# A change to a kernel

A Trainium2 kernel in raw Bass. Each change is traced through the code before it is run; then its result is given, and at the end why.

## The inputs

From the reference program:

~~~python
D_MODEL = 1024
BATCH = 1
SEQ = 1024
DEPTH = 2
MEM_LEN = 256
A_HEADS = 8
A_HEAD_DIM = 64
IDX_HEADS = 4
IDX_DIM = 64
TOPK_MAX = 256
B_HEADS = 4
B_QK_DIM = 64
B_V_DIM = 2 * B_QK_DIM
MIX_WIDTH = A_HEADS * A_HEAD_DIM + B_HEADS * B_V_DIM
MEM_HEADS = 4
MEM_HEAD_DIM = D_MODEL // MEM_HEADS
D_FF = 2816
CONV_WIDTH = 3
ROPE_THETA = 500000.0
ROPE_FRACTION = 4
Q_BLOCK = 128
EPS = 1e-6
SPLITS = (A_HEADS * A_HEAD_DIM, A_HEAD_DIM, A_HEAD_DIM,
          IDX_HEADS * IDX_DIM, IDX_DIM, IDX_HEADS,
          2 * B_HEADS * B_QK_DIM, 2 * B_HEADS * B_QK_DIM, B_HEADS * B_V_DIM)
IN_WIDTH = sum(SPLITS)
kernel_name = 'hybrid_dsa_diffattn_convglu_trunk'
_drawn_inputs = setup_inputs
def setup_inputs(seed: int = 0) -> dict:
    key = jax.random.key(seed)
    ks = jax.random.split(key, 24)
    f32 = jnp.float32
    def nrm(k, shape, scale):
        return jax.random.normal(k, shape, f32) * scale
    def gain(k, shape):
        return 1.0 + 0.02 * jax.random.normal(k, shape, f32)
    offset = jax.random.randint(ks[2], (BATCH, 1), 0, 1024, dtype=jnp.int32)
    positions = offset + jnp.arange(SEQ, dtype=jnp.int32)[None, :]
    return {
        'x': nrm(ks[0], (BATCH, SEQ, D_MODEL), 1.0),
        'mem': nrm(ks[1], (BATCH, MEM_LEN, D_MODEL), 1.0),
        'positions': positions,
        'mix_norm_g': gain(ks[3], (DEPTH, D_MODEL)),
        'w_in': nrm(ks[4], (DEPTH, D_MODEL, IN_WIDTH), D_MODEL ** -0.5),
        'lambda_q1': nrm(ks[5], (DEPTH, B_QK_DIM), 0.1),
        'lambda_k1': nrm(ks[6], (DEPTH, B_QK_DIM), 0.1),
        'lambda_q2': nrm(ks[7], (DEPTH, B_QK_DIM), 0.1),
        'lambda_k2': nrm(ks[8], (DEPTH, B_QK_DIM), 0.1),
        'diff_norm_g': gain(ks[9], (DEPTH, B_V_DIM)),
        'w_out': nrm(ks[10], (DEPTH, MIX_WIDTH, D_MODEL), MIX_WIDTH ** -0.5),
        'mem_attn_norm_g': gain(ks[11], (DEPTH, D_MODEL)),
        'mem_norm_g': gain(ks[12], (DEPTH, D_MODEL)),
        'w_q_mem': nrm(ks[13], (DEPTH, D_MODEL, D_MODEL), D_MODEL ** -0.5),
        'w_kv_mem': nrm(ks[14], (DEPTH, D_MODEL, 2 * D_MODEL), D_MODEL ** -0.5),
        'w_o_mem': nrm(ks[15], (DEPTH, D_MODEL, D_MODEL), D_MODEL ** -0.5),
        'ffn_norm_g': gain(ks[16], (DEPTH, D_MODEL)),
        'w_gate_up': nrm(ks[17], (DEPTH, D_MODEL, 2 * D_FF), D_MODEL ** -0.5),
        'conv_w': nrm(ks[18], (DEPTH, CONV_WIDTH, D_FF), CONV_WIDTH ** -0.5),
        'conv_b': nrm(ks[19], (DEPTH, D_FF), 0.02),
        'w_down': nrm(ks[20], (DEPTH, D_FF, D_MODEL), D_FF ** -0.5),
        'final_norm_g': gain(ks[21], (D_MODEL,)),
    }
def setup_inputs(seed=0):
    import zlib
    import numpy as np
    out = dict(_drawn_inputs(seed))
    spreads = {}
    factors = {'diff_norm_g': 3.555,
     'mem_attn_norm_g': 8.0,
     'mem_norm_g': 8.0,
     'ffn_norm_g': 3.036,
     'conv_b': 4.238,
     'final_norm_g': 2.742}
    for name, (base, spread) in spreads.items():
        noise = np.random.default_rng([zlib.crc32(name.encode()), seed]).standard_normal(out[name].shape)
        drawn = base * np.exp(spread * noise) if base else spread * noise
        out[name] = __import__('jax').numpy.asarray(drawn.astype(out[name].dtype))
    for name, factor in factors.items():
        out[name] = (out[name] * factor).astype(out[name].dtype)
    return out
~~~

## The kernel

This version passes the check below. Parts that the changes do not touch are left out, as marked.

~~~python
from contextlib import ExitStack
import math
import numpy as np
import concourse.bass as bass
from concourse import mybir
DEPTH, T, D, MEM, F = 2, 1024, 1024, 256, 2816
P = 128
KC = D // P
NB = T // P
HALF = 512
A_HEADS, DH, I_HEADS, B_HEADS = 8, 64, 4, 4
TOPK = 256
EPS = 1e-6
NEG = -1.0e30
FG = [4, 8, 5, 5]
NF = F // P
SEL = [qb for qb in range(NB) if (qb + 1) * P > TOPK]
SO = [P * qb * (qb + 1) // 2 for qb in range(NB)]
SC_W = P * NB * (NB + 1) // 2
HALF_ROT, REST = 8, 48
W_RA, W_RB, W_IQ, W_VA, W_KA = 14 * HALF_ROT, 16 * HALF_ROT, 5 * REST, DH + I_HEADS + REST, DH + I_HEADS
R_RA1, R_RA2, R_IQ = 0, W_RA, 2 * W_RA
R_VA = R_IQ + W_IQ
R_KB = R_VA + W_VA
R_RB1 = R_KB + 8 * REST
R_RB2 = R_RB1 + W_RB
R_QB = R_RB2 + W_RB
R_QA = R_QB + 8 * REST
C_VB = R_QA + 8 * REST
IN_W = C_VB + B_HEADS * P
G_MIX, G_MQ, G_MK, G_FF, G_DIFF = 0, 8, 16, 24, 32
G_CB, G_CW, G_LAM = 33, 33 + NF, 33 + 4 * NF
# ... lines 33 to 50 left out
UNITS = weight_units()
# ... lines 52 to 72 left out
def parts(n):
    kind, _, kc, _ = UNITS[n]
    return [range(0, kc // 2), range(kc // 2, kc)] if kind in ("out", "km", "vm") else [range(kc)]
def splits(n, part=-1):
# ... lines 77 to 79 left out
TILES = [n for n in range(N_PROJ) if UNITS[n][0] != "vb"]
TILE_ROW = {}
# ... lines 82 to 86 left out
def section_tiles(n):
    return TILES.index(n) + 1
TILES_OF = {m: [r for r, n in enumerate(TILES) if section(n) == m] for m in range(N_PROJ + 1)}
VW_AFTER = U_AT["kb", 0]
I_BLOCKS = {U_AT["kb", 0]: [7, 6], U_AT["kb", 1]: [5, 4], U_AT["kb", 2]: [3, 2]}
I_LAST = U_AT["kb", 2]
ROUNDS = {n: 2 for n in range(I_LAST + 2, N_PROJ)}
# ... lines 94 to 99 stand in the diff
    for u in range(len(steps) + 3):
        if u < len(steps):
            ev += [("S", *steps[u], 0), ("S", *steps[u], 1)]
        if u >= 3:
            ev.append(("V", *steps[u - 3]))
        if 2 <= u < len(steps) + 2:
            ev.append(("T", *steps[u - 2]))
    return ev
def a_units():
    return [(qb, g) for qb in reversed(range(NB)) for g in range(2)]
def layer_jobs():
    j = []
    for n in range(N_PROJ):
        kind, i, _, _ = UNITS[n]
        if kind != "vb":
            j.append(("unit", n))
        elif i[1] == 0:
# ... lines 117 to 123 stand in the diff
        j += [("TM0", 0), ("TM0", 1)] * (n == U_AT["out", 1])
    for m in range(KC):
# ... lines 126 to 138 left out
def a_events():
    un = a_units()
    ev = []
    for v in range(len(un) + 2):
# ... lines 143 to 154 stand in the diff
JOBS = [(0, "X", tb) for tb in range(NB)] + [(l, *job) for l in range(DEPTH) for job in layer_jobs()]
JOBS += [(DEPTH - 1, "Y", 0), (DEPTH - 1, "ssqc", 3)] + [(DEPTH - 1, "Y", tb) for tb in range(1, NB)]
# ... lines 157 to 162 stand in the diff
def program(nc, x, mem, pos, cols, gfin, w_in, w_out, w_q, w_kv, w_o, w_gu, w_dn, ident_in, vecs_in, cmask_in, h_spill, qk_spill, v_spill, cs_spill, act_spill, out):
    f32, f32r, i32, i16, u16, u8, i8 = (mybir.dt.float32, mybir.dt.float32r, mybir.dt.int32, mybir.dt.int16, mybir.dt.uint16, mybir.dt.uint8, mybir.dt.int8)
    ALU, ACT, AX = mybir.AluOpType, mybir.ActivationFunctionType, mybir.AxisListType
    ctx = ExitStack()
    with ctx:
        base = (nc.sbuf_base + 63) // 64 * 64
        def at(name, shape, dt, off):
            return nc.alloc_sbuf_tensor_at(name, shape, dt, offset=base + off)
        KB = 1024
        XH, XL, RING, TAB, HB, AB = 0, 32 * KB, 64 * KB, 88 * KB, 96 * KB, 128 * KB
# ... lines 173 to 176 left out
        pt_a = at("pt_a", [P, 2, NB, HALF], f32, XH)
        p_a = at("p_a", [P, 2, 4, T], f32, XL)
# ... lines 179 to 194 left out
        v_pair = at("v_pair", [P, 2, T], f32, HB + 24 * KB)
        v_b = [v_pair[:, s, :] for s in range(2)]
        out_b = at("out_b", [P, B_HEADS, NB, P], f32, XH)
        pt_b = at("pt_b", [P, NB, HALF], f32, XH + 16 * KB)
        xmore = at("xmore", [P, 2, T], f32, XL + 24 * KB)
        off = [0]
        def ab(name, shape, dt=f32, start=None):
            if start is not None:
                off[0] = start
            w = int(np.prod(shape[1:]))
            t = at(name, shape, dt, AB + off[0] * 4)
            off[0] += w // 2 if dt in (i16, u16) else w
            assert off[0] <= AB_W, (name, off[0])
            return t
        score = ab("score", [P, SC_W], start=0)
        va = ab("va", [P, NB, DH])
        wi = ab("wi", [P, NB, I_HEADS])
        xb_at = off[0]
        xbuf = ab("xbuf", [P, 3, T])
        qa_at = off[0]
        q_a = ab("q_a", [P, A_HEADS, T], f32r)
# ... lines 216 to 218 left out
        y = [ab(f"y{i}", [P, T], start=xb_at if i == 0 else None) for i in range(2)]
# ... lines 220 to 224 left out
        k_high = ab("k_high", [P, sc_w], i16, start=off[0] - 64)
        cs_raw = ab("cs_raw", [P, 2, T], start=AB_W - 2 * T)
# ... lines 227 to 234 stand in the diff
        mem_tok = ab("mem_tok", [P, 2, D])
        vmf = ab("vmf", [P, KC, MEM])
# ... lines 237 to 271 left out
        ident, cmask = ident_r[:, :].bitcast(f32), cmask_r[:, :].bitcast(f32)
# ... lines 273 to 276 left out
        eps = cst("eps", [P, 1])
# ... lines 278 to 282 left out
        above = cst("above", [P, sum(qb + 1 for qb in BY_ACT) * P], u8)
# ... lines 284 to 293 left out
        cnt, ties_ok = cst("cnt", [P, nsel]), cst("ties_ok", [P, nsel])
        mxb, nbb, smb = (cst(n, [P, 2, 2]) for n in ("mxb", "nbb", "smb"))
        rcb = at("rcb", [P, B_HEADS * NB, 2], f32, TAB)
        ratio = cst("ratio", [P, 2])
        ssb, rsb = (at(n, [P, B_HEADS * NB], f32, TAB + KB * k) for k, n in ((1, "ssb"), (2, "rsb")))
        mxa, nba, sma, rca = (cst(n, [P, 2, 4]) for n in ("mxa", "nba", "sma", "rca"))
        qs, nqs = cst("qs", [P, NB]), cst("nqs", [P, NB])
        sq_junk = cst("sq_junk", [P, 4, P], u8)
# ... lines 302 to 305 left out
        thr = thr_i[:, :].bitcast(f32)
        ps = [ctx.enter_context(nc.psum_tensor(f"ps{s}", [P, T], f32)) for s in range(SETS)]
        sems = {}
        def sem(name):
            sems[name] = ctx.enter_context(nc.semaphore(name))
            return sems[name]
        const_dma, ident_dma, pos_dma, const_done, tab_step, out_dma = (
            sem(n) for n in ("const_dma", "ident_dma", "pos_dma", "const_done", "tab_step", "out_dma"))
        x_dma = [sem(f"x_dma{tb}") for tb in range(NB)]
        full = [sem(f"full{s}") for s in range(SETS)]
        drained = [sem(f"drained{s}") for s in range(SETS)]
# ... lines 317 to 332 stand in the diff
        gu_dma = [sem(f"gu_dma{k}") for k in range(2)]
        act_out = [sem(f"act_out{k}") for k in range(2)]
        act_in = [sem(f"act_in{k}") for k in range(KC)]
        NR = len(TILES)
        per_layer = {
# ... lines 338 to 351 stand in the diff
        def after(eng, s, n):
            v = now["layer"] * per_layer[s] + n
            if v > 0:
                eng.wait_ge(s, v)
        def name(job, l=None):
            return (now["layer"] if l is None else l,) + job
        def bank(job):
            return ps[J[name(job)] % SETS]
        def wait_full(eng, job, l=None):
            eng.wait_ge(full[J[name(job, l)] % SETS], J[name(job, l)] // SETS + 1)
        def wait_drained(eng, job, l=None):
            eng.wait_ge(drained[J[name(job, l)] % SETS], J[name(job, l)] // SETS + 1)
# ... lines 364 to 403 left out
        def full_of(job):
            return full[J[name(job)] % SETS]
        def drained_of(job):
            return drained[J[name(job)] % SETS]
        def rows_of(r):
            return slice(0, UNITS[TILES[r]][3])
        def source(r):
            kind, i, _, _ = UNITS[TILES[r]]
# ... lines 412 to 419 left out
        def exps(i):
            i %= 6
            return xbuf[:, i, :] if i < 3 else xmore[:, i - 3, :] if i < 5 else xlast[:, :]
        def by_vector(job):
            return job[1] >= 3 and job == a_transposes(job[1], job[2])[-1]
        def evacuate_ta(eng, job, v):
            _, qb, g, k = job
            nk = min(2, qb + 1 - k)
# ... lines 428 to 434 stand in the diff
        @block.sync
        def _(sp):
# ... lines 437 to 451 left out
            def load_queries(dst, first_rows, heads, done, t=slice(0, T)):
                for part in range(2):
                    load(dst, DH * part, part, first_rows, heads, done, t)
# ... lines 455 to 458 left out
            def load_index():
                after(sp, spill_dma, 16 * KC)
                after(sp, xlo_done, KC)
                sp.wait_ge(rstd_ready, NORMS * now["layer"] + 1)
                wait_spilled(4)
                rows, late = (R_RA1 + HALF_ROT, R_RA2 + HALF_ROT, R_IQ + REST), min(I_BLOCKS[VW_AFTER]) * P
                load_keys([k_idx[:, part:part + 1, :] for part in range(2)], (R_RA1, R_RA2, R_IQ), 1, idx_dma)
                load_queries(q_idx[:, :, :], rows, I_HEADS, idx_dma, slice(late, T))
                load_queries(q_idx[:, :, :], rows, I_HEADS, idx_rest, slice(SEL[0] * P, late))
            def load_head(h):
                k = h % 2
# ... lines 470 to 494 stand in the diff
            def load_pair(f):
                for tile, c0 in zip(gu_raw[f % 2], (P * f, F + P * f)):
# ... lines 497 to 523 left out
            for g in range(DEPTH * U):
# ... lines 525 to 528 left out
                if kind == "down":
                    grp, col = i
                    src = w_dn[l, F0[grp] * P:(F0[grp] + kc) * P, col * P:(col + 1) * P]
                elif kind == "vb":
                    src = w_in[l, kc * P * i[1]:kc * P * (i[1] + 1), C_VB + c * i[0]:C_VB + c * (i[0] + 1)]
                elif n < N_PROJ:
                    src = w_in[l, :, TILE_ROW[n]:TILE_ROW[n] + c]
# ... lines 536 to 581 left out
                    wait_spilled(section_tiles(U_AT["qb", 2]))
# ... lines 583 to 596 left out
        def _(pool):
# ... lines 598 to 609 left out
            def scale_up(f):
                wait_drained(pool, ("GU", f))
                nc.gpsimd.tensor_tensor(up[:, 0:HALF], up[:, 0:HALF], rstd_f[:, 0:HALF], ALU.mult).then_inc(scaled, 1)
# ... lines 613 to 619 left out
                nc.gpsimd.tensor_tensor(cv[:, f % 2, :], cv[:, f % 2, :], up[:, :], ALU.mult).then_inc(ga_done, 1)
# ... lines 621 to 629 stand in the diff
                for n in range(1, U + 1):
# ... lines 631 to 643 left out
        def _(act):
# ... lines 645 to 668 left out
            def root(i):
                job = ("ssq", i)
                wait_full(act, job)
                A(rstds[i][:, :], bank(job)[:, :], ACT.Ln, scale=1.0 / D, bias=eps[:, 0:1]).then_inc(drained_of(job), 1)
                wait_drained(act, job)
                A(rstds[i][:, :], rstds[i][:, :], ACT.Exp, scale=-0.5).then_inc(rstd_ready, 1)
            def root_columns(i):
                job, r = ("ssqc", i), now["layer"] + i // NORMS
                wait_full(act, job)
                A(rcol_l[:, :], bank(job)[:, 0:NB], ACT.Ln, scale=1.0 / D, bias=eps[:, 0:1]).then_inc(drained_of(job), 1)
                wait_drained(act, job)
                A(rcol[:, :], rcol_l[:, :], ACT.Exp, scale=-0.5).then_inc(rcol_ready, 1)
                act.wait_ge(rcol_ready, r + 1)
            def evacuate_t(h, qb):
                job, c = ("T", h, qb), qb % 4
                wait_full(act, job)
                if h or qb > 3:
# ... lines 686 to 691 stand in the diff
                after(act, probe_done, r)
                keys = high_keys if r <= 17 else low_keys
                a = 0
                for b, qb in enumerate(BY_ACT):
                    w = (qb + 1) * P
                    A(signs[:, a:a + w], keys(nv + b), ACT.Sign, bias=probe_a[:, b:b + 1],
                      accum_out=cnt_a[:, b:b + 1]).then_inc(count_done, 1)
# ... lines 699 to 728 left out
            for l in range(DEPTH):
# ... lines 730 to 743 left out
                def high_part(r):
# ... lines 745 to 749 left out
                    else:
                        after(act, src_done, r + 1)
                        src = source(r)
# ... lines 753 to 778 left out
                for n in range(1, N_PROJ + 1):
# ... lines 780 to 783 left out
                    if n == VW_AFTER + 1:
# ... lines 785 to 787 left out
                        A(va[:, :, :], cols_vw[:, :, 0:DH], ACT.Copy)
                        A(wi[:, :, :], cols_vw[:, :, DH:DH + I_HEADS], ACT.Copy).then_inc(drained_of(job), 1)
# ... lines 790 to 792 left out
                        values(UNITS[n - 1][1][0])
# ... lines 794 to 800 stand in the diff
                        for c in range(2):
                            after(act, nb_ready, 2 * u + c + 1)
                            A(exps(2 * u + c)[:, 0:n], bank(("S", h, qb, c))[:, 0:n], ACT.Exp, scale=qs[:, qb:qb + 1],
                              bias=nbb[:, u % 2, c:c + 1], accum_out=smb[:, u % 2, c:c + 1]).then_inc(drained_of(("S", h, qb, c)), 1)
                    elif ev[0] == "S" and ev[1] * NB + ev[2] - 1 in B_STEPS:
                        count_above()
# ... lines 807 to 831 stand in the diff
                    elif ev[0] == "TA" and not by_vector(ev):
                        evacuate_ta(act, ev, v)
                    elif ev[0] == "VA":
                        wait_full(act, ev)
                        _, qb, g = ev
                        rows = slice(DH * g, DH * g + DH)
                        A(mixed[rows, 0:4, qb * P:(qb + 1) * P], bank(ev)[rows, 0:HALF].rearrange("p (t q) -> p t q", q=P), ACT.Copy).then_inc(drained_of(ev), 1)
                wait_drained(act, ("VA",) + units[-1])
                act.dma_start(mem_tok[:, :, :], mem[0, :, :].rearrange("(b p) d -> p b d", p=P)).then_inc(mem_dma, 16)
                for k in range(KC):
                    A(xs_hi[:, k, :], mixed[:, k, :], ACT.Copy).then_inc(xhi_done, 1)
                for k in range(KC):
                    after(act, xlo_done, KC + k + 1)
                    after(act, back_dma[k % 2], 16 * (k // 2))
                    act.dma_start(h_t[:, k, :], h_spill[k, :, :]).then_inc(back_dma[k % 2], 16)
                for n in range(U_AT["out", 0], U_AT["vm", KC - 1] + 1):
                    split_hi(n + 1)
                    kind, m, _, _ = UNITS[n]
# ... lines 850 to 1022 left out
        def _(dve):
# ... lines 1024 to 1026 left out
            def link(ins):
                step[0] += 1
                ins.then_inc(dve_step, 1)
                dve.wait_ge(dve_step, step[0])
                return step[0]
            def mark(ins):
                step[0] += 1
                ins.then_inc(dve_step, 1)
                return step[0]
# ... lines 1036 to 1129 left out
            for l in range(DEPTH):
# ... lines 1131 to 1229 left out
                def index_scores(blocks, c):
                    for qb in blocks:
                        n = (qb + 1) * P
                        s = score[:, SO[qb]:SO[qb] + n]
                        for h in range(I_HEADS):
# ... lines 1235 to 1238 left out
                            else:
                                after(dve, idx_done, c)
                                ins = V.scalar_tensor_tensor(s, relu_b[:, c % 2, 0:n], w, s, ALU.mult, ALU.add)
# ... lines 1242 to 1258 left out
                dve.wait_ge(dve_step, step[0])
# ... lines 1260 to 1263 left out
                for b, qb in enumerate(BY_ACT):
                    mark(V.memset(need_a[:, b:b + 1], float(2 * TOPK - (qb + 1) * P)))
                first_probe(0)
                for n in range(I_LAST + 2, N_PROJ + 1):
                    prepare(n)
                    if n in ROUNDS:
                        search_round(lambda: low_parts(n))
                    else:
# ... lines 1272 to 1277 stand in the diff
                    if u < B_HEADS * NB:
                        for c in range(2):
                            job = ("S", h, qb, c)
                            wait_full(dve, job)
                            link(V.reduce_max(mxb[:, u % 2, c:c + 1], bank(job)[:, 0:n], AX.X))
                            V.tensor_scalar(nbb[:, u % 2, c:c + 1], mxb[:, u % 2, c:c + 1], nqs[:, qb:qb + 1], None, ALU.mult).then_inc(nb_ready, 1)
                    if u:
                        ph, pq = divmod(u - 1, NB)
                        w = (pq + 1) * P
                        wait_drained(dve, ("S", ph, pq, 0))
                        wait_drained(dve, ("S", ph, pq, 1))
                        k = (u - 1) % 2
                        link(V.reciprocal(rcb[:, u - 1, :], smb[:, k, :]))
                        link(V.scalar_tensor_tensor(ratio[:, k:k + 1], smb[:, k, 0:1], lam[:, l:l + 1], rcb[:, u - 1, 1:2], ALU.mult, ALU.mult))
                        e0, e1 = exps(2 * u - 2)[:, 0:w], exps(2 * u - 1)[:, 0:w]
                        V.scalar_tensor_tensor(e0, e1, ratio[:, k:k + 1], e0, ALU.mult, ALU.add).then_inc(ab_ready, 1)
                    if u - 1 in B_STEPS:
                        next_probes()
                    if u in B_STEPS:
# ... lines 1297 to 1351 stand in the diff
                def residual(n, m):
                    job = ("unit", n)
                    wait_full(dve, job)
                    V.tensor_tensor(h_t[:, m, :], h_t[:, m, :], bank(job)[:, :], ALU.add).then_inc(drained_of(job), 1)
                for m in range(KC):
                    after(dve, back_dma[m % 2], 16 * (m // 2 + 1))
                    residual(U_AT["out", m], m)
                    if m == 0:
                        after(dve, ms_done, 3)
                        link(V.reciprocal(rsm[:, :], sdm[:, :]))
                        for b in range(2):
                            V.tensor_scalar(mem_tok[:, b, :], mem_tok[:, b, :], rsm[:, b:b + 1], None, ALU.mult).then_inc(memn_done, 1)
# ... lines 1364 to 1404 left out
                def sum_blocks(blocks):
                    for b in blocks:
# ... lines 1407 to 1410 left out
                        if b in RAW_FIRST:
                            after(dve, xraw_done, RAW_FIRST.index(b) + 1)
                            kk, half, op = {"X1": (4 + k, 1, ALU.add), "X3": (k, 1, ALU.subtract), "X4": (4 + k, 0, ALU.subtract)}[kind]
                            ins = V.scalar_tensor_tensor(dst, h_quarter(kk, half), packs[:, l, G_FF + kk:G_FF + kk + 1], dst, ALU.mult, op)
                        else:
# ... lines 1416 to 1421 left out
                            ins = V.tensor_tensor(dst, h_quarter(kk, 0), h_quarter(kk, 1), ALU.add)
# ... lines 1423 to 1558 left out
        def _(pe):
# ... lines 1560 to 1625 left out
            def scores(dst, q, k_hi, k_lo, n, last=True):
# ... lines 1627 to 1635 left out
            for l in range(DEPTH):
# ... lines 1637 to 1643 left out
                for n in range(1, N_PROJ):
                    kind, i, _, _ = UNITS[n]
# ... lines 1646 to 1649 left out
                    if n == VW_AFTER:
                        job = ("TVW",)
                        dst = claim(job)
                        wait_drained(pe, ("unit", U_AT["va", 0]))
                        for tb in range(NB):
                            ins = nc.tensor.transpose(dst[:, tb * P:tb * P + W_KA], y[TILES.index(U_AT["va", 0]) % 2][0:W_KA, tb * P:(tb + 1) * P],
                                                      ident[0:W_KA, 0:W_KA])
                        ins.then_inc(full_of(job), 1)
                        after(pe, idx_dma, 16 * 18)
                    if n == VW_AFTER + 1:
                        after(pe, idx_rest, 16 * 6)
                    for qb in I_BLOCKS.get(n, []):
                        for h in range(I_HEADS):
# ... lines 1663 to 1696 stand in the diff
                        continue
# ... lines 1698 to 1704 stand in the diff
                        for qb in range(NB):
# ... lines 1706 to 1712 stand in the diff
                                ins = nc.tensor.transpose(dst[:, a:a + P], p_a[:, g, i, k * P:(k + 1) * P], ident)
                    elif ev[0] == "VA":
                        qb = ev[1]
                        pair = (dst, claim(("VA", qb, 1)))
                        for k in range(qb + 1):
# ... lines 1718 to 1724 stand in the diff
                    ins.then_inc(full_of(ev), 1)
                for n in range(U_AT["out", 0], U_AT["vm", KC - 1] + 1):
                    kind, m, _, _ = UNITS[n]
# ... lines 1728 to 1843 left out
    qa, ka, va, qi, ki, wi, qb, kb, vb = np.split(np.arange(IN_W), np.cumsum([512, 64, 64, 256, 64, 4, 512, 512]))
# ... lines 1845 to 1854 left out
    ident = np.eye(P, dtype=np.float32)
# ... lines 1856 to 1866 left out
    v_spill = nc.dram_tensor("v_spill", (B_HEADS, P, T), mybir.dt.float32, kind="Internal").ap()
# ... lines 1868 to 1873 left out
~~~

## The check

Each version is built for the chip and then run in the instruction-level simulator with its race detector on. The run must end, and the outputs must be finite and agree with the reference within bounds. A version can fail by a data race, a semaphore race, a deadlock, NaN or inf, wrong values, a read of memory that it has not written, or a refusal by the build. The simulator fills memory that was never written with NaN and refuses most reads of bytes that still belong to an earlier tile. The race detector takes semaphore waits and drains, with what follows from them, as order. Queue order serves between TensorE's matmuls and transposes, except in the row-tile case below; on another engine it does not order a compute instruction's write after an earlier compute instruction's read, whatever the distance. It also counts as data races, when nothing orders them, two engines on one PSUM bank and 32-partition quadrant, reads included; two matmuls from different row tiles of one tiling mode into one bank and quadrant; and two Pool instructions in which different Q7 cores both read or both write the same 16 partitions, the cores being counted from each operand's start partition. A wait on an engine's compute instruction covers its earlier compute instructions. Most reads of SBUF or PSUM bytes last written under another tensor's name are refused, padding included.

## Change 1, to the kernel above

~~~diff
--- before.py
+++ after.py
@@ -94,6 +94,7 @@
 ROUNDS[section(U_AT["rb", 0])] = 1
 ROUNDS[U_AT["vb", (0, 1)]] = ROUNDS[U_AT["vb", (1, 1)]] = 3
 B_STEPS = [h * NB + qb for h in range(B_HEADS) for qb in range(NB // 2)][:33 - sum(ROUNDS.values())]
+B_LATE = 3
 def b_events():
     ev = []
     steps = [divmod(u, NB) for u in range(B_HEADS * NB)]
@@ -117,7 +118,7 @@
             j += [("VB", i[0], 0), ("VB", i[0], 1)]
         j += [("ssq", 0), ("ssqc", 0)] * (n == 0) + [("TVW",)] * (n == VW_AFTER)
         j += [("I", qb, h) for qb in I_BLOCKS.get(n, []) for h in range(I_HEADS)]
-    j += b_events() + a_events()
+    j += b_events()[:-B_LATE] + a_events()
     o = U_AT["out", 0]
     for n in range(o, U_AT["vm", KC - 1] + 1):
         j.append(("unit", n))
@@ -143,12 +144,18 @@
         done = v // 2 - 1 if v % 2 and v >= 3 else None
         scores = [("SA", *un[v], i) for i in range(4)] if v < len(un) else []
         turned = a_transposes(*un[v - 1]) if 1 <= v <= len(un) else []
-        ev += scores[:3]
         if v == 0:
-            ev += [("TB", h) for h in range(B_HEADS)]
+            late = b_events()[-B_LATE:]
+            ev += scores[:1] + late[:2] + scores[1:3] + late[2:]
+        else:
+            ev += scores[:3]
+        if v == 2:
+            ev += [("TB", h) for h in range(2, B_HEADS)]
         if done is not None:
             ev += [("VA", un[2 * done][0], g) for g in range(2)]
         ev += turned[:1] + scores[3:] + turned[1:]
+        if v == 1:
+            ev += [("TB", h) for h in range(2)]
     return ev
 def a_transposes(qb, g):
     return [("TA", qb, g, k) for k in range(0, qb + 1, 2)]
@@ -157,6 +164,9 @@
 J = {name: n for n, name in enumerate(JOBS)}
 assert len(J) == len(JOBS)
 SETS = 4
+N_POOL = 3
+FIRST_SEL = (B_HEADS - 1) * NB + 1
+assert FIRST_SEL > B_STEPS[-1] + 1
 BY_VEC, BY_ACT = SEL[:4], SEL[4:]
 TAB_STEPS = 12
 NORMS = 3
@@ -227,8 +237,9 @@
         lw = (SEL[0] + 1) * P
         k_low_rest = ab("k_low_rest", [P, sc_w - lw], u16, start=AB_W - (sc_w - lw) // 2)
         k_low_first = at("k_low_first", [P, lw], u16, TAB + 4 * KB)
-        tie = ab("tie", [P, T], start=xb_at)
-        rank = ab("rank", [P, T])
+        tie_next = ab("tie_next", [P, T], start=xb_at)
+        rank_next = ab("rank_next", [P, T])
+        tie_first, rank_first = at("tie_first", [P, T], f32, HB), at("rank_first", [P, T], f32, HB + 4 * KB)
         qm = ab("qm", [P, KC, T], start=0)
         xm_hi = ab("xm_hi", [P, KC, MEM], f32r, start=0)
         xm_lo = ab("xm_lo", [P, KC, MEM], f32r)
@@ -317,16 +328,18 @@
         w_dma = [sem(f"w_dma{s}") for s in range(2)]
         (hi_done, lo_done, sq_done, acc_done, y_done, xhi_done, xlo_done, pack_dma, spill_dma, mem_dma,
          dve_step, src_done, idx_done, nb_ready, ab_ready, nba_ready, rca_ready,
-         rstd_ready, exa_done, pa_ready, root_done, lam_step, ms_done, memn_done, memh_done, meml_done, nbm_ready, pm_ready,
+         rstd_ready, exa_done, pa_pool, pa_dve, root_done, lam_step, ms_done, memn_done, memh_done, meml_done, nbm_ready, pm_ready,
          gate_c, conv_done, silu_done, ahi_done, alo_done, rsm_done, sum_done, phi_done, plo_done, product_done, first_kept, second_read, c12_read, c21_read, gate_done, ga_done, xraw_done, xsum_done, up_read, qhi_done, qlo_done, vb_read, v_out, idx_dma, idx_rest, qa_dma, probe_done, count_done, low_done, thr_done, halves_go,
          cs_out, cs_in, rcol_step, rcol_ready, xs_read, scaled) = (sem(n) for n in (
              "hi_done", "lo_done", "sq_done", "acc_done", "y_done", "xhi_done", "xlo_done", "pack_dma", "spill_dma",
              "mem_dma", "dve_step", "src_done", "idx_done",
-             "nb_ready", "ab_ready", "nba_ready", "rca_ready", "rstd_ready", "exa_done", "pa_ready", "root_done", "lam_step", "ms_done",
+             "nb_ready", "ab_ready", "nba_ready", "rca_ready", "rstd_ready", "exa_done", "pa_pool", "pa_dve", "root_done", "lam_step", "ms_done",
              "memn_done", "memh_done", "meml_done", "nbm_ready", "pm_ready", "gate_c", "conv_done", "silu_done",
              "ahi_done", "alo_done", "rsm_done", "sum_done", "phi_done", "plo_done", "product_done", "first_kept", "second_read", "c12_read", "c21_read", "gate_done", "ga_done", "xraw_done", "xsum_done", "up_read", "qhi_done", "qlo_done", "vb_read", "v_out", "idx_dma", "idx_rest",
              "qa_dma", "probe_done", "count_done", "low_done", "thr_done", "halves_go", "cs_out", "cs_in", "rcol_step", "rcol_ready", "xs_read", "scaled"))
         stack_dma = [sem(f"stack_dma{k}") for k in range(2)]
+        v_dma = [sem(f"v_dma{k}") for k in range(2)]
+        qa_last = sem("qa_last")
         hi_out = [sem(f"hi_out{k}") for k in range(2)]
         lo_out = [sem(f"lo_out{k}") for k in range(2)]
         back_dma = [sem(f"back_dma{k}") for k in range(2)]
@@ -338,14 +351,14 @@
             spill_dma: 16 * KC, mem_dma: 16, src_done: NR - 6, qhi_done: NR, qlo_done: NR, vb_read: 2,
             hi_out[0]: 8 * NR, hi_out[1]: 8 * NR, lo_out[0]: 8 * NR, lo_out[1]: 8 * NR,
             idx_done: len(SEL) * I_HEADS, nb_ready: 2 * B_HEADS * NB, ab_ready: B_HEADS * NB, nba_ready: 8 * NB, exa_done: 8 * NB,
-            pa_ready: 8 * NB, rca_ready: 8 * NB, root_done: 1, ms_done: 3, memn_done: 2, memh_done: 2, meml_done: 2, nbm_ready: 8, pm_ready: 8,
+            pa_pool: 2 * N_POOL * NB, pa_dve: 2 * (4 - N_POOL) * NB, rca_ready: 8 * NB, root_done: 1, ms_done: 3, memn_done: 2, memh_done: 2, meml_done: 2, nbm_ready: 8, pm_ready: 8,
             gate_c: NF, conv_done: 2 * NF, silu_done: NF, scaled: NF - 1, ahi_done: NF, alo_done: NF, rsm_done: B_HEADS,
             sum_done: len(SUMS) * (NF - 1), phi_done: NQ, plo_done: NQ, product_done: (NPR - 2) * (NF - 1), first_kept: NF - 1, second_read: NF - 1,
             c12_read: NF - 1, c21_read: NF - 1, gate_done: NF, ga_done: NF, xraw_done: len(RAW_FIRST), xsum_done: len(SUM_FIRST),
             up_read: KC - 1, gu_dma[0]: 32 * ((NF - 1) // 2), gu_dma[1]: 32 * (NF // 2), act_out[0]: 8 * NF, act_out[1]: 8 * NF,
-            v_out: 16, idx_dma: 16 * 18, idx_rest: 16 * 6, qa_dma: 16 * 24, probe_done: 33, count_done: 33 * len(BY_ACT), low_done: len(SEL), thr_done: 1,
+            v_out: 16, idx_dma: 16 * 18, idx_rest: 16 * 6, qa_dma: 16 * 18, qa_last: 16 * 6, v_dma[0]: 16, v_dma[1]: 16, probe_done: 33, count_done: 33 * len(BY_ACT), low_done: len(SEL), thr_done: 1,
             xhi_done: 5 * KC + NBL, xlo_done: 4 * KC + NBL, xs_read: KC - 1,
-            stack_dma[0]: 16 * 37, stack_dma[1]: 16 * 37, back_dma[0]: 16 * 4, back_dma[1]: 16 * 4}
+            stack_dma[0]: 16 * 36, stack_dma[1]: 16 * 36, back_dma[0]: 16 * 4, back_dma[1]: 16 * 4}
         per_layer.update({act_in[k]: 16 * len(range(k, NF, KC)) for k in range(KC)})
         X_MIX, X_OUT, X_QM, X_FF = 0, KC, 2 * KC, 3 * KC
         now = {"layer": 0}
@@ -428,7 +441,7 @@
             wait_full(eng, job)
             if qb < NB - 1:
                 wait_full(eng, ("VA", qb + 1, g))
-            dst, src = pt_a[:, g, k:k + nk, :].rearrange("p k q -> p (k q)"), bank(job)[:, 0:nk * HALF]
+            dst, src = pt_a[:, 1 - g, k:k + nk, :].rearrange("p k q -> p (k q)"), bank(job)[:, 0:nk * HALF]
             ins = nc.vector.tensor_copy(dst, src) if by_vector(job) else nc.scalar.activation(dst, src, mybir.ActivationFunctionType.Copy)
             ins.then_inc(drained_of(job), 1)
         block = ctx.enter_context(nc.Block())
@@ -470,25 +483,24 @@
                 load_queries(q_b[k][:, :, :], (R_RB1 + 16 * h, R_RB2 + 16 * h, R_QB + 2 * REST * h), 2, stack_dma[k])
                 load_keys([k_b[k][:, part, :, :] for part in range(2)], (R_RA1 + 48 + 16 * h, R_RA2 + 48 + 16 * h, R_KB + 2 * REST * h), 2,
                           stack_dma[k])
-                if h >= 2:
-                    sp.dma_start(v_pair[:, k, :], v_spill[h, :, :]).then_inc(stack_dma[k], 16)
-            def load_sparse(h0, h1):
-                load_queries(q_a[:, h0:h1, :], (R_RB1 + 64 + 8 * h0, R_RB2 + 64 + 8 * h0, R_QA + REST * h0), h1 - h0, qa_dma)
+            def load_values(h):
+                sp.dma_start(v_pair[:, h % 2, :], v_spill[h, :, :]).then_inc(v_dma[h % 2], 16)
+            def load_sparse(h0, h1, done):
+                load_queries(q_a[:, h0:h1, :], (R_RB1 + 64 + 8 * h0, R_RB2 + 64 + 8 * h0, R_QA + REST * h0), h1 - h0, done)
             def attention_loads():
                 wait_full(sp, ("unit", N_PROJ - 1))
                 wait_spilled(NR)
                 load_head(1)
-                load_sparse(0, 6)
-                wait_full(sp, ("S", 1, 3, 1))
-                wait_full(sp, ("V", 0, NB - 1))
-                load_head(2)
+                load_sparse(0, 7, qa_dma)
+                for h in range(2, B_HEADS):
+                    wait_full(sp, ("S", h - 2, NB - 1, 1))
+                    load_head(h)
+                    wait_full(sp, ("V", h - 2, NB - 1))
+                    load_values(h)
                 after(sp, thr_done, 1)
                 load_keys([k_a[:, part:part + 1, :] for part in range(2)], (R_RA1 + 40, R_RA2 + 40, R_VA + W_KA), 1, qa_dma)
-                wait_full(sp, ("S", 2, 3, 1))
-                wait_full(sp, ("V", 1, NB - 1))
-                load_head(3)
-                wait_full(sp, ("T", B_HEADS - 1, NB - 1))
-                load_sparse(6, 8)
+                after(sp, ab_ready, B_HEADS * NB - 2)
+                load_sparse(7, 8, qa_last)
             def pair_used(f):
                 after(sp, plo_done, NPR * (f - 1) + 5)
                 after(sp, sum_done, len(SUMS) * f)
@@ -621,9 +633,9 @@
             def normalise_probabilities():
                 for v, (qb, g) in enumerate(a_units()):
                     n = (qb + 1) * P
-                    for i in range(4):
+                    for i in range(N_POOL):
                         after(pool, rca_ready, 4 * v + i + 1)
-                        nc.gpsimd.tensor_scalar(p_a[:, g, i, 0:n], p_a[:, g, i, 0:n], rca[:, v % 2, i:i + 1], None, ALU.mult).then_inc(pa_ready, 1)
+                        nc.gpsimd.tensor_scalar(p_a[:, g, i, 0:n], p_a[:, g, i, 0:n], rca[:, v % 2, i:i + 1], None, ALU.mult).then_inc(pa_pool, 1)
             split_lo(0)
             for l in range(DEPTH):
                 now["layer"] = l
@@ -686,6 +698,14 @@
                     wait_full(act, ("V", *divmod(h * NB + qb - 4, NB)))
                 A(pt_b[:, 0:qb + 1, c * P:(c + 1) * P], bank(job)[:, 0:(qb + 1) * P].rearrange("p (k q) -> p k q", q=P),
                   ACT.Copy).then_inc(drained_of(job), 1)
+            def evacuate_v(h, qb):
+                job = ("V", h, qb)
+                wait_full(act, job)
+                u, src = h * NB + qb, bank(job)[:, 0:P]
+                if u > 3:
+                    wait_drained(act, ("V", *divmod(u - 4, NB)))
+                A(out_b[:, h, qb, :], src, ACT.Copy, scale=rcb[:, u, 0:1])
+                A(sq_junk[:, u % 4, :], src, ACT.Square, scale=rcb[:, u, 0:1], accum_out=ssb[:, u:u + 1]).then_inc(drained_of(job), 1)
             rounds = [0]
             def count_above():
                 r = rounds[0] = rounds[0] + 1
@@ -794,7 +814,7 @@
                     for _ in range(ROUNDS.get(n, 0)):
                         count_above()
                 after(act, v_out, 16)
-                for ev in b_events():
+                for ev in b_events()[:-B_LATE]:
                     if ev[0] == "S" and ev[3] == 1:
                         h, qb = ev[1], ev[2]
                         u, n = h * NB + qb, (qb + 1) * P
@@ -807,25 +827,26 @@
                     elif ev[0] == "T":
                         evacuate_t(ev[1], ev[2])
                     elif ev[0] == "V":
-                        h, qb = ev[1], ev[2]
-                        wait_full(act, ev)
-                        u, src = h * NB + qb, bank(ev)[:, 0:P]
-                        if u > 3:
-                            wait_drained(act, ("V", *divmod(u - 4, NB)))
-                        A(out_b[:, h, qb, :], src, ACT.Copy, scale=rcb[:, u, 0:1])
-                        A(sq_junk[:, u % 4, :], src, ACT.Square, scale=rcb[:, u, 0:1], accum_out=ssb[:, u:u + 1]).then_inc(drained_of(ev), 1)
-                for i in range(4, 8):
-                    wait_drained(act, ("V", B_HEADS - 1, i))
-                A(ssb[:, :], ssb[:, :], ACT.Sqrt, scale=1.0 / P, bias=eps[:, 0:1]).then_inc(root_done, 1)
+                        evacuate_v(ev[1], ev[2])
+                def root_heads():
+                    for i in range(4, 8):
+                        wait_drained(act, ("V", B_HEADS - 1, i))
+                    A(ssb[:, :], ssb[:, :], ACT.Sqrt, scale=1.0 / P, bias=eps[:, 0:1]).then_inc(root_done, 1)
                 units = a_units()
                 for ev in a_events():
-                    v = units.index((ev[1], ev[2])) if len(ev) > 2 else None
+                    v = units.index((ev[1], ev[2])) if ev[0] in ("SA", "TA", "VA") else None
                     if ev[0] == "SA":
                         _, qb, g, i = ev
                         n = (qb + 1) * P
                         after(act, nba_ready, 4 * v + i + 1)
                         A(p_a[:, g, i, 0:n], p_a[:, g, i, 0:n], ACT.Exp, scale=qs[:, qb:qb + 1], bias=nba[:, v % 2, i:i + 1],
                           accum_out=sma[:, v % 2, i:i + 1]).then_inc(exa_done, 1)
+                        if (v, i) == (0, 3):
+                            root_heads()
+                    elif ev[0] == "T":
+                        evacuate_t(ev[1], ev[2])
+                    elif ev[0] == "V":
+                        evacuate_v(ev[1], ev[2])
                     elif ev[0] == "TB":
                         wait_full(act, ev)
                         A(mixed[:, 4 + ev[1], :], bank(ev)[:, :], ACT.Copy, scale=g_diff[:, l:l + 1]).then_inc(drained_of(ev), 1)
@@ -1272,6 +1293,28 @@
                         low_parts(n)
                     for _ in range(ROUNDS.get(n, 1) - 1):
                         search_round()
+                chosen = {}
+                def selection(b, part):
+                    qb = SEL[b]
+                    n = (qb + 1) * P
+                    flag, last = above, b == len(SEL) - 1
+                    tie, rank = (tie_first, rank_first) if last else (tie_next, rank_next)
+                    s, t = score[:, SO[qb]:SO[qb] + n], thr[:, b:b + 1]
+                    if part == 0:
+                        mark(V.tensor_scalar(tie[:, 0:n], s, t, None, ALU.is_equal))
+                        link(V.tensor_scalar(flag[:, 0:n], s, t, None, ALU.is_gt, ALU.add, accum_out=cnt[:, b:b + 1]))
+                        chosen[b] = mark(V.tensor_scalar(ties_ok[:, b:b + 1], cnt[:, b:b + 1], -1.0, float(TOPK), ALU.mult, ALU.add))
+                        return
+                    dve.wait_ge(dve_step, chosen[b])
+                    if part == 1:
+                        ins = V.tensor_tensor_scan(rank[:, 0:n], tie[:, 0:n], tie[:, 0:n], 0.0, ALU.add, ALU.max)
+                    elif part == 2:
+                        ins = V.scalar_tensor_tensor(rank[:, 0:n], rank[:, 0:n], ties_ok[:, b:b + 1], tie[:, 0:n], ALU.is_gt, ALU.mult)
+                    elif part == 3:
+                        ins = V.scalar_tensor_tensor(s, s, t, rank[:, 0:n], ALU.is_lt, ALU.add)
+                    else:
+                        ins = V.tensor_scalar(s, s, NEG, None, ALU.mult)
+                    chosen[b] = mark(ins)
                 for u in range(B_HEADS * NB + 1):
                     h, qb = divmod(u, NB)
                     n = (qb + 1) * P
@@ -1297,55 +1340,59 @@
                         start_round()
                     if u - 1 == B_STEPS[-1]:
                         threshold()
-                after(dve, root_done, 1)
-                link(V.reciprocal(rsb[:, :], ssb[:, :]))
-                for h in range(B_HEADS):
-                    V.tensor_tensor(out_b[:, h, :, :], out_b[:, h, :, :], rsb[:, h * NB:(h + 1) * NB].unsqueeze(2).to_broadcast([P, NB, P]),
-                                    ALU.mult).then_inc(rsm_done, 1)
-                def selection(b):
-                    qb = SEL[b]
-                    n = (qb + 1) * P
-                    flag = above
-                    s, t = score[:, SO[qb]:SO[qb] + n], thr[:, b:b + 1]
-                    mark(V.tensor_scalar(tie[:, 0:n], s, t, None, ALU.is_equal))
-                    link(V.tensor_scalar(flag[:, 0:n], s, t, None, ALU.is_gt, ALU.add, accum_out=cnt[:, b:b + 1]))
-                    link(V.tensor_scalar(ties_ok[:, b:b + 1], cnt[:, b:b + 1], -1.0, float(TOPK), ALU.mult, ALU.add))
-                    link(V.tensor_tensor_scan(rank[:, 0:n], tie[:, 0:n], tie[:, 0:n], 0.0, ALU.add, ALU.max))
-                    link(V.scalar_tensor_tensor(rank[:, 0:n], rank[:, 0:n], ties_ok[:, b:b + 1], tie[:, 0:n], ALU.is_gt, ALU.mult))
-                    link(V.scalar_tensor_tensor(s, s, t, rank[:, 0:n], ALU.is_lt, ALU.add))
-                    link(V.tensor_scalar(s, s, NEG, None, ALU.mult))
+                    if u - FIRST_SEL in range(5):
+                        selection(len(SEL) - 1, u - FIRST_SEL)
                 units = a_units()
                 def normalise(v, i):
                     qb, g = units[v]
                     n = (qb + 1) * P
                     after(dve, exa_done, 4 * v + i + 1)
-                    if v >= 2:
-                        after(dve, pa_ready, 4 * v + i - 7)
+                    if v >= 2 and i < N_POOL:
+                        after(dve, pa_pool, N_POOL * (v - 2) + i + 1)
                     V.reciprocal(rca[:, v % 2, i:i + 1], sma[:, v % 2, i:i + 1]).then_inc(rca_ready, 1)
-                selection(len(SEL) - 1)
+                def scale_probabilities(v, i):
+                    qb, g = units[v]
+                    n = (qb + 1) * P
+                    after(dve, rca_ready, 4 * v + i + 1)
+                    V.tensor_scalar(p_a[:, g, i, 0:n], p_a[:, g, i, 0:n], rca[:, v % 2, i:i + 1], None, ALU.mult).then_inc(pa_dve, 1)
+                def scale_head(h):
+                    if h == 0:
+                        after(dve, root_done, 1)
+                        link(V.reciprocal(rsb[:, :], ssb[:, :]))
+                    V.tensor_tensor(out_b[:, h, :, :], out_b[:, h, :, :], rsb[:, h * NB:(h + 1) * NB].unsqueeze(2).to_broadcast([P, NB, P]),
+                                    ALU.mult).then_inc(rsm_done, 1)
                 prev = None
                 for ev in a_events():
-                    v = units.index((ev[1], ev[2])) if len(ev) > 2 else None
+                    v = units.index((ev[1], ev[2])) if ev[0] in ("SA", "TA", "VA") else None
                     if ev[0] == "SA":
                         _, qb, g, i = ev
                         n = (qb + 1) * P
                         if v >= 2 and i == 0:
                             wait_full(dve, a_transposes(*units[v - 2])[-1])
+                        if i == 0 and g == 0 and qb in SEL:
+                            dve.wait_ge(dve_step, chosen[SEL.index(qb)])
                         wait_full(dve, ev)
                         V.tensor_tensor_reduce(out=p_a[:, g, i, 0:n], in0=bank(ev)[:, 0:n], in1=score[:, SO[qb]:SO[qb] + n],
                                                scale=1.0, scalar=-3.0e38, op0=ALU.add, op1=ALU.max,
                                                accum_out=mxa[:, v % 2, i:i + 1]).then_inc(drained_of(ev), 1)
                         if prev:
                             normalise(*prev)
-                        prev = (v, i)
                         wait_drained(dve, ev)
                         V.tensor_scalar(nba[:, v % 2, i:i + 1], mxa[:, v % 2, i:i + 1], nqs[:, qb:qb + 1], None, ALU.mult).then_inc(nba_ready, 1)
-                        if g == 0 and i == 3 and qb - 1 in SEL:
-                            selection(SEL.index(qb - 1))
+                        if prev and prev[1] >= N_POOL:
+                            scale_probabilities(*prev)
+                        prev = (v, i)
+                        if qb - 1 in SEL and 1 <= 4 * g + i <= 5:
+                            if (v, i) == (0, 1):
+                                wait_full(dve, ("T", B_HEADS - 1, NB - 1))
+                            selection(SEL.index(qb - 1), 4 * g + i - 1)
+                        if v == 1:
+                            scale_head(i)
                     elif ev[0] == "TA" and by_vector(ev):
                         evacuate_ta(dve, ev, v)
                     if ev == ("SA",) + units[-1] + (3,):
                         normalise(*prev)
+                        scale_probabilities(*prev)
                 for k in range(KC):
                     after(dve, xhi_done, KC + k + 1)
                     V.tensor_tensor(xs_lo[:, k, :], mixed[:, k, :], xs_hi[:, k, :].bitcast(f32), ALU.subtract).then_inc(xlo_done, 1)
@@ -1663,34 +1710,38 @@
                             job = ("I", qb, h)
                             scores(claim(job), q_idx[:, h, qb * P:(qb + 1) * P], k_idx[:, 0, :], k_idx[:, 1, :],
                                    (qb + 1) * P).then_inc(full_of(job), 1)
+                def turn_differences(dst, h, qb):
+                    u = h * NB + qb
+                    after(pe, ab_ready, u + 1)
+                    for k in range(qb + 1):
+                        ins = nc.tensor.transpose(dst[:, k * P:(k + 1) * P], exps(2 * u)[:, k * P:(k + 1) * P], ident)
+                    return ins
+                def times_values(dst, h, qb):
+                    if h >= 2 and qb == 0:
+                        after(pe, v_dma[h % 2], 16)
+                    wait_drained(pe, ("T", h, qb))
+                    i = qb % 4
+                    for k in range(qb + 1):
+                        ins = M(dst[:, 0:P], pt_b[:, k, i * P:(i + 1) * P], v_b[h % 2][:, k * P:(k + 1) * P], start=(k == 0), stop=(k == qb))
+                    return ins
                 pe.wait_ge(const_done, 2)
-                for ev in b_events():
+                for ev in b_events()[:-B_LATE]:
                     dst = claim(ev)
                     if ev[0] == "S":
                         _, h, qb, c = ev
                         s, n = h % 2, (qb + 1) * P
                         if qb == 0 and c == 0:
-                            after(pe, stack_dma[s], 16 * (18 if h < 2 else 37))
+                            after(pe, stack_dma[s], 16 * (18 if h < 2 else 36))
                             if h < 2:
                                 for i in range(2):
                                     wait_drained(pe, ("VB", 0, i))
                         scores(dst, q_b[s][:, c, qb * P:(qb + 1) * P], k_b[s][:, 0, c, :], k_b[s][:, 1, c, :], n, last=False)
                         M(dst[:, n - P:n], ident_r[:, :], cmask_r[:, :], start=False, stop=True).then_inc(full_of(ev), 1)
                     elif ev[0] == "T":
-                        _, h, qb = ev
-                        u = h * NB + qb
-                        after(pe, ab_ready, u + 1)
-                        for k in range(qb + 1):
-                            ins = nc.tensor.transpose(dst[:, k * P:(k + 1) * P], exps(2 * u)[:, k * P:(k + 1) * P], ident)
-                        ins.then_inc(full_of(ev), 1)
+                        turn_differences(dst, ev[1], ev[2]).then_inc(full_of(ev), 1)
                     elif ev[0] == "V":
-                        _, h, qb = ev
-                        i = qb % 4
-                        wait_drained(pe, ("T", h, qb))
-                        for k in range(qb + 1):
-                            ins = M(dst[:, 0:P], pt_b[:, k, i * P:(i + 1) * P], v_b[h % 2][:, k * P:(k + 1) * P], start=(k == 0), stop=(k == qb))
-                        ins.then_inc(full_of(ev), 1)
-                after(pe, qa_dma, 16 * 24)
+                        times_values(dst, ev[1], ev[2]).then_inc(full_of(ev), 1)
+                after(pe, qa_dma, 16 * 18)
                 units = a_units()
                 for ev in a_events():
                     if ev[0] == "VA" and ev[2] == 1:
@@ -1698,7 +1749,13 @@
                     dst = claim(ev)
                     if ev[0] == "SA":
                         _, qb, g, i = ev
+                        if ev == ("SA", NB - 1, 1, 3):
+                            after(pe, qa_last, 16 * 6)
                         ins = scores(dst, q_a[:, 2 * i + g, qb * P:(qb + 1) * P], k_a[:, 0, :], k_a[:, 1, :], (qb + 1) * P)
+                    elif ev[0] == "T":
+                        ins = turn_differences(dst, ev[1], ev[2])
+                    elif ev[0] == "V":
+                        ins = times_values(dst, ev[1], ev[2])
                     elif ev[0] == "TB":
                         h = ev[1]
                         after(pe, rsm_done, h + 1)
@@ -1706,7 +1763,8 @@
                             ins = nc.tensor.transpose(dst[:, qb * P:(qb + 1) * P], out_b[:, h, qb, :], ident)
                     elif ev[0] == "TA":
                         _, qb, g, k0 = ev
-                        after(pe, pa_ready, 4 * units.index((qb, g)) + 4)
+                        after(pe, pa_pool, N_POOL * units.index((qb, g)) + N_POOL)
+                        after(pe, pa_dve, (4 - N_POOL) * (units.index((qb, g)) + 1))
                         for k in range(k0, min(k0 + 2, qb + 1)):
                             for i in range(4):
                                 a = (k - k0) * HALF + i * P
@@ -1718,7 +1776,7 @@
                             for g in range(2):
                                 if k % 2 == 0:
                                     wait_drained(pe, ("TA", qb, g, k))
-                                ins = M(pair[g][DH * g:DH * g + DH, 0:HALF], va[:, k, :], pt_a[:, g, k, :], start=(k == 0), stop=(k == qb))
+                                ins = M(pair[g][DH * g:DH * g + DH, 0:HALF], va[:, k, :], pt_a[:, 1 - g, k, :], start=(k == 0), stop=(k == qb))
                                 if k == qb and g == 0:
                                     ins.then_inc(full_of(("VA", qb, 0)), 1)
                         ev = ("VA", qb, 1)
~~~

### Trace

1. Hunks in order.
   - `B_LATE = 3`, and the job list takes `b_events()[:-B_LATE]`.
   - `a_events` inserts the three late events and moves the `TB` jobs to v=1 and v=2.
   - `N_POOL`, `FIRST_SEL` and an assert are added.
   - `tie`/`rank` become `tie_next`/`rank_next` (AB, at `xb_at`) and `tie_first`/`rank_first` (HB, HB+4K).
   - `pa_ready` splits into `pa_pool`/`pa_dve`; `v_dma[2]` and `qa_last` are new; `stack_dma` goes from 37 to 36.
   - `pt_a` is indexed by `1 - g`.
   - The loads of heads, values and `q_a` are regrouped.
   - Pool scales 3 of 4 probabilities.
   - `evacuate_v` and `root_heads` are factored out, and `root_heads` moves.
   - Selection is cut into five parts; `scale_probabilities` and `scale_head` are new on VectorE.
   - TensorE gets helpers and new waits.

2. Late events. The 32 steps give u up to 34. At u=33 the list appends V(30), T(31); at u=34 it appends V(31). The last three are therefore V(3,6), T(3,7), V(3,7). In `a_events` v=0 is SA0, V(3,6), T(3,7), SA1, SA2, V(3,7), SA3. ScalarE, VectorE, TensorE and JOBS walk this same list, and each set number `J % 4` is looked up by the job's name, so they agree. `len(ev) > 2` would have looked up T and V in `units`; `ev[0] in ("SA", "TA", "VA")` avoids that.

3. Does v=0 deadlock? T(3,7) on TensorE needs `ab_ready` 32. VectorE's STT at u=32 of the B loop gives it before any SA work. V(3,7) needs T drained, which ScalarE does after exp SA0. That exp needs `nba_ready` 1, and VectorE gives it once SA0 is full and `chosen` is met. SA1 makes VectorE wait for T(3,7) full, and T precedes SA1 on TensorE. No cycle forms.

4. Does the `1 - g` flip clobber `out_b` or `pt_b`? `pt_a` slot 0 covers XH to XH+16K, exactly `out_b` (4·8·128·4 = 16 KiB). Slot 1 is exactly `pt_b`. Unit (7,0) writes slot 1 from TA(7,0,0) at v=1. TensorE issued V(3,7), the last `pt_b` reader, earlier, and `wait_full(eng, job)` on TA covers it. Unit (7,1) writes slot 0 at v=2. There the list is SA0..2, TB2, TB3, then TA, so every `out_b` read is done. The VA matmul reads `1 - g` too, and later units wait for VA(qb+1, g), whose slot matches.

5. TB waits. `scale_head(i)` runs at v=1 with i=0..3. i=0 waits `root_done`, issued by ScalarE after exp (0,3), whose `root_heads` waits for drained V(3,4..7). V(3,7) comes before SA3 on ScalarE. TB0 and TB1 end v=1, TB2 and TB3 stand in v=2, and `rsm_done` reaches 4 during v=1. Met.

6. Probability semaphores. Pool gives 3 per unit: 3·16 = 48 = `2 * N_POOL * NB`. VectorE gives 1 per unit: 16. TA for unit 0 waits `pa_pool` 3 and `pa_dve` 1. `scale_probabilities(0,3)` runs in VectorE's SA step (v=1, i=0), while TensorE reaches TA(7,0,0) after SA2 of v=1. A middle unit, v=8, waits 27 and 9. The last unit gets its scale in the `units[-1]` branch, where `prev` is (15,3). The counts hold.

7. Same-engine reuse: does `rca[:, v%2, 3]` get rewritten with only queue order after VectorE's own read? At v+2, i=0, VectorE executes `wait_full(dve, a_transposes(*units[v - 2])[-1])`. That TA came after TensorE's `pa_dve` wait for unit v, so the read is ordered. The same wait covers `p_a[:, g, 3]`. For i<3, `pa_pool` ≥ 3(v-2)+i+1 names precisely the Pool read. The read of `rca` itself follows `after(dve, rca_ready, 4 * v + i + 1)`, which the Trainium skill's warning on same-engine read-after-write demands.

8. Selection parts. SEL is 2..7. Block 7 runs parts 0..4 at u=25..29. `thr` is ready, since the assert needs B_STEPS[-1]+1 < 25. Each part waits `chosen[b]`, and SA(7,0,0) waits the last. Block 6 uses 4g+i = 1..5, so all five parts finish before SA(6,0,0). `tie` is fully written over n before the scan reads it. The last block handled, qb=2, comes during qb=3.

9. Temporaries. `tie_next` and `rank_next` lie on `xbuf` slots 0 and 1. The last users are exps(60) and exps(61), that is T(3,6) and the STT for u=30. VectorE waits for T(3,7) full at (0,1), which follows T(3,6) and `ab_ready` 32. T(3,7) itself reads slot 62%6 = 2. `tie_first` lies in HB. The places of `q_b` and `k_b` are left out. If head 2 is there, S(2,7,1) was read before S(3,1), which VectorE awaits at u=25; if head 3 were there, its scores would break. Two heads need 24 KiB each, and HB below `v_pair` and XL below `xmore` each leave exactly 24 KiB. Head 0 loads before the projections release XL, so even heads fit HB.

10. `p_a` over `xmore`: g=1, i=2,3 is XL+24K up. exps(63) is slot 3, consumed by the STT behind `ab_ready` 32, which precedes T(3,7) and hence SA of v=1. Closed.

11. Head loads. `load_head(h)` waits S(h-2,7,1), the last reader of that q/k pair; `load_values` waits V(h-2,7). TensorE waits `stack_dma` 16·36 and `v_dma` 16 at qb=0. Each `load_head` is 6+12 = 18 DMAs, so 36 is right. No increment for head 2 is issued until head 0's wait of 18 has passed. V(0,7) at u=10 and V(1,7) at u=18 precede S(3,0) at u=24, so no cycle.

12. `q_a`: 6 (heads 0..6) + 12 keys = 18 DMAs, then 6 for head 7. Head 7 is used only by g=1, i=3, first in SA(7,1,3), which waits `qa_last`. Its load waits `ab_ready` 30: that frees slot 5, last used as exps(59), an e1 read only by VectorE. The open question is head 6, now loaded before `thr_done`. Could it cover live keys? `k_high`'s offset and `xlast`'s place are left out. The high keys serve rounds up to 17, and the assert forces at least 21 rounds into the projections, so `k_high` is dead near that load. `k_low_rest` ends at AB_W; head 6 ends 1024 words below `q_a`'s end. A conflict is possible only through unseen lines.

13. Legality and waits: `v_spill` reads come after V(0,7), which follows ScalarE's `v_out` wait. The new VectorE scale is SBUF to SBUF. No PSUM access gains a second engine at once; each claim still waits for the drained set.

14. Weighing: no printed line gives a fault. The riskiest new access is the early `q_a` head 6 load, closed only partly by the 21-round count; next is `tie_first` in HB, closed by VectorE's wait on S(3,1). The forecast is a pass, with a data race as the alternative.

Verdict before the run: it passes the check (chance of passing: 77 in 100).

### Result

The version passed the check. It also gave the right result on a Trainium2 chip.

## Why change 1 passed

A near version failed with a data race:

~~~text
RaceCondition: Single-core race (core 0)
WRITE(tie_first_98) without proper synchronization with prior op READ(q_b0_69) which is PE instruction #1618, but this WRITE is only synchronized with PE instructions through #1611.
Prior Instruction I-16027 :  PE Matmult out=[dt.float32@ps2_set+512:[[1024, 128], [1, 128]]] in=[dt.float32r@k_b0_71_set+2560:[[4096, 128], [1, 128]], dt.float32r@q_b0_69_set+512:[[2048, 128], [1, 128]]] start_tensor_calc=False stop_tensor_calc=False tile_size=(128, 128) tile_position=(0, 0) 
[cut]
~~~

From that version to this one:

~~~diff
--- before.py
+++ after.py
@@ -166,4 +166,6 @@
 SETS = 4
 N_POOL = 3
+FIRST_SEL = (B_HEADS - 1) * NB + 1
+assert FIRST_SEL > B_STEPS[-1] + 1
 BY_VEC, BY_ACT = SEL[:4], SEL[4:]
 TAB_STEPS = 12
@@ -1339,6 +1341,6 @@
                     if u - 1 == B_STEPS[-1]:
                         threshold()
-                    if u - 2 - B_STEPS[-1] in range(5):
-                        selection(len(SEL) - 1, u - 2 - B_STEPS[-1])
+                    if u - FIRST_SEL in range(5):
+                        selection(len(SEL) - 1, u - FIRST_SEL)
                 units = a_units()
                 def normalise(v, i):
~~~

The weakest place is the first selection. `tie_first` sits at `HB`, and the near version's message shows that it shares bytes with `q_b0`. Part 0 writes it on VectorE, so every TensorE score that reads those bytes of `q_b0` must be finished by then.

`FIRST_SEL = (B_HEADS - 1) * NB + 1` is 25. At u=25 VectorE has already executed `wait_full(dve, job)` for S(3,1,c). Head 3 uses slot 1, and its scores follow S(2,7,1), the last `q_b0` reader, on TensorE's queue. A wait on a TensorE compute instruction covers its earlier compute instructions, a rule of the check.

The near version began at `B_STEPS[-1] + 2`. Its message has VectorE's write of `tie_first` ordered through #1611 but not after #1618. That matmul reads `q_b0` at column 512 and `k_b0` at 2560 = 2048 + 512, so it is block 4, c=0. Likely it is S(2,4,0), and the write came at u=19 (`B_STEPS[-1]` = 17, inferred), when only S(2,3,1) had been awaited. The assert keeps `threshold()` before u=25. The chip result of the near version is not run.

The trace in hindsight. The forecast was right. Step 9 decided it: VectorE awaits S(3,1) at u=25, after S(2,7,1), the last reader of the slot-0 query buffer. Its placement of even heads in HB rested on left-out lines and a size argument; the message's `q_b0` confirms it.

Step 8 is false in "Each part waits `chosen[b]`": part 0 sets `chosen[b]` and returns before the wait, so parts 1 to 4 wait. Nothing depends on it.

Step 12 left head 6's early load against the keys open, on unseen offsets. The simulator pass shows no conflict there for this version, and its 21 rounds are right: the assert allows at most 12 entries in `B_STEPS`.

To carry over. When scratch for a moved computation is laid over another buffer, find that buffer's last reader and check that the writer's first trip has a wait reaching it; a start index tied to something else, such as the search rounds, does not give that order.
